# A change to a kernel

A Trainium2 kernel in raw Bass. Each change is traced through the code before it is run; then its result is given, and at the end why.

## The inputs

From the reference program:

~~~python
D_MODEL = 1024
BATCH = 1
SEQ = 256
DEPTH = 2
DEC_BATCH = 1
DEC_SEQ = 32
PAST_LEN = 256
CHUNK = 64
N_AB_LAYERS = (DEPTH + 1) // 2
N_RET_LAYERS = DEPTH // 2
EPS = 1e-6
GLA_HEADS = 4
GLA_DK = 64
GLA_DV = 128
GLA_QK = GLA_HEADS * GLA_DK
A_WIDTH = GLA_HEADS * GLA_DV
GLA_GATE_RANK = 16
GLA_TAU = 16.0
A_COLS = 2 * GLA_QK + A_WIDTH + GLA_GATE_RANK + A_WIDTH
A_SPLITS = [GLA_QK, 2 * GLA_QK, 2 * GLA_QK + A_WIDTH, 2 * GLA_QK + A_WIDTH + GLA_GATE_RANK]
RWKV_HEADS = 8
RWKV_N = 64
B_WIDTH = RWKV_HEADS * RWKV_N
RWKV_DECAY_LORA = 64
RWKV_A_LORA = 64
RWKV_GATE_LORA = 128
RWKV_GN_EPS = 64e-5
B_COLS = 3 * B_WIDTH + RWKV_DECAY_LORA + RWKV_A_LORA + RWKV_GATE_LORA
B_SPLITS = [B_WIDTH, 2 * B_WIDTH, 3 * B_WIDTH, 3 * B_WIDTH + RWKV_DECAY_LORA,
            3 * B_WIDTH + RWKV_DECAY_LORA + RWKV_A_LORA]
RET_HEADS = 4
RET_DK = D_MODEL // RET_HEADS
RET_DV = 2 * D_MODEL // RET_HEADS
RET_QK = RET_HEADS * RET_DK
RET_V = RET_HEADS * RET_DV
D_FF = 2816
~~~

The reference program's inputs, by name, type and shape:

~~~text
x_prompt: float32 [1, 256, 1024]
x_sample: float32 [1, 32, 1024]
state_gla: float32 [1, 1, 4, 64, 128]
state_rwkv: float32 [1, 1, 8, 64, 64]
state_shift: float32 [1, 1, 1, 1792]
state_ret: float32 [1, 1, 4, 256, 512]
norm_mix: float32 [2, 1024]
norm_ffn: float32 [2, 1024]
norm_final: float32 [1024]
ab_w_in: float32 [1, 1024, 3344]
ab_w_out: float32 [1, 1024, 1024]
gla_w_gate2: float32 [1, 16, 256]
gla_b_gate: float32 [1, 256]
gla_norm: float32 [1, 128]
rwkv_mu: float32 [1, 1792]
rwkv_w0: float32 [1, 512]
rwkv_w2: float32 [1, 64, 512]
rwkv_a0: float32 [1, 512]
rwkv_a2: float32 [1, 64, 512]
rwkv_g2: float32 [1, 128, 512]
rwkv_k_k: float32 [1, 512]
rwkv_k_a: float32 [1, 512]
rwkv_r_k: float32 [1, 8, 64]
rwkv_gn_g: float32 [1, 512]
rwkv_gn_b: float32 [1, 512]
ret_w_in: float32 [1, 1024, 6144]
ret_gn_g: float32 [1, 2048]
ret_gn_b: float32 [1, 2048]
ret_w_out: float32 [1, 2048, 1024]
ffn_w1: float32 [1, 1024, 2816]
ffn_w3: float32 [1, 1024, 2816]
ffn_w2: float32 [1, 2816, 1024]
moe_router: float32 [1, 1024, 8]
moe_w1: float32 [1, 8, 1024, 2816]
moe_w3: float32 [1, 8, 1024, 2816]
moe_w2: float32 [1, 8, 2816, 1024]
~~~

## The kernel

This version passes the check below. Parts that the changes do not touch are left out, as marked.

~~~python
from contextlib import ExitStack
import numpy as np
import concourse.bass as bass
from concourse import mybir
from concourse.alu_op_type import AluOpType as ALU
ACT = mybir.ActivationFunctionType
F32 = mybir.dt.float32
I32 = mybir.dt.int32
AX_X = mybir.AxisListType.X
P = 128
D, KD = 1024, 8
TP, TS = 256, 32
T = TP + TS
C = 32
NCH = T // C
GROUPS = [(0, 128), (128, 128), (256, 32)]
# ... lines 17 to 23 left out
RINGX = 11
# ... lines 25 to 35 left out
def const_array():
# ... lines 37 to 61 left out
    last = np.array([255, 127, 31])
# ... lines 63 to 73 left out
VEC = {}
_n = 0
for _name, _w in ROWS:
    if _name == "ret_gn_g":
        _n = P
    VEC[_name] = (_n, _w)
    _n += _w
NVEC = _n
class Tally:
    def __init__(self, sem, name=""):
        self.sem, self.name, self.base, self.k, self.i, self.per = sem, name, 0, 0, None, 0
    def enter(self, i, per):
        self.base, self.k, self.i, self.per = self.base + self.k, 0, i, per
    def leave(self, n):
        assert self.k in (0, self.per), (self.name, self.k, self.per)
        self.base, self.k, self.i = self.base + self.per * n, 0, None
    def value(self, d=0):
        v = self.base + self.k + d
        return v if self.i is None else self.i * self.per + v
    def low(self, d=0):
        return self.base + self.k + d
    def made(self, ins, n=1):
        ins.then_inc(self.sem, n)
        self.k += n
        return ins
    def wait(self, eng, d=0):
        eng.wait_ge(self.sem, self.value(d))
    def next(self, eng, n=1):
        self.k += n
        eng.wait_ge(self.sem, self.value())
    def link(self, eng, ins):
        self.made(ins)
        eng.wait_ge(self.sem, self.value())
SEMAPHORES = """
    unit_used slot_free ret_stored rounds_known squares square_sums normed in_const in_rows vec_turned in_x
    x_copied x_turned first_block in_lora ga_block gate_in gate_blocks lora_in gate_out lora_out lora_mixed
    gla_evac gla_feats gla_scores gla_turned gla_vt gla_kx gla_updates gla_masked gla_states gla_o gla_osq
# ... lines 111 to 123 stand in the diff
RW_PER = dict(unit_used=3, rw_evac=3, rw_ksq=1, rw_ksum=1, rw_state_in=1, rw_state_turned=1, rw_feats=1, rw_turned=3,
              rw_plain=1, rw_state_put=1, rw_tok=3, rw_bkx=3, rw_scores=3, rw_scored=3, rw_q=1, rw_squared=12, rw_power=12,
              rw_grow=12, rw_grown=12, rw_akv=1, rw_x=1, rw_gh=1, rw_ghs=1, rw_mn=3, rw_z=1, rw_yi=1, rw_mns=3, rw_step=8,
              rw_state=9, rw_zs=1, rw_ys=1, rw_final=1, rw_y=1, rw_mean=1, rw_ysq=1, rw_var=1, rw_read=1, rw_kroot=1,
              rw_yis=1, rw_out=1, rw_centred=1, rw_root=1, dve_chain=17)
FFN_PER = dict(unit_used=6, first_block=6, ffn_made=6, ffn_silu=6)
DOWN_PER = dict(unit_used=3)
RET_PER = dict(unit_used=6, first_block=6, ret_done=1, ret_evac=12, ret_vturned=1, ret_rotated=1, ret_kturned=1, ret_scores=1,
               ret_vtok=1, ret_ktok=1, ret_att=1, ret_state_in=16, ret_o=1, ret_states=1, ret_stated_p=1, ret_stated_s=1, ret_osb=1, ret_mean=1,
               ret_osq=1, ret_var=1, ret_centred=1, ret_root=1, ret_buffer=1, dve_chain=5)
X_PER = dict(x_give=1, x_taken=1, x_h=1, x_read=11, slot_free=33, x_y=1, x_added=8, x_out=8, x_silu=11)
def program(nc, a, o):
    with ExitStack() as ctx:
        layer0 = ExitStack()
        def sb(name, shape, where=ctx, dt=F32):
            return where.enter_context(nc.sbuf_tensor(name, shape, dt))
        ps = ctx.enter_context(nc.psum_tensor("ps", [P, 8, 512], F32))
        sem = {}
# ... lines 142 to 145 left out
        ring = sb("ring", [P, RING, KD * 256])
        const = sb("const", [P, const_layout()[1]])
        rows = sb("rows", [P, 2, P])
        vec = sb("vec", [P, NVEC])
        omka = sb("omka", [P, 4])
        xT = sb("xT", [P, KD, T])
        hT = sb("hT", [P, KD, T])
        yT = sb("yT", [P, KD, T])
        rstd = sb("rstd", [P, 2, T])
        w_router = sb("w_router", [P, KD, NEXP])
        def K(name, lo=0, n=None):
            at, w = const_layout()[0][name]
            return const[:, at + lo:at + (w if n is None else lo + n)]
        def V(name, j=0, n=1):
            return vec[:, VEC[name][0] + j:VEC[name][0] + j + n]
        epsb = sb("epsb", [P, 8])
        def eps(e):
            return epsb[:, (EPS, 64e-5, None, 1e-5).index(e):][:, 0:1]
# ... lines 164 to 224 left out
        R = ExitStack()
        yR = sb("yR", [P, 16, T], R)
        rqk = sb("rqk", [P, 4, T], R)
        rvf = sb("rvf", [P, 4, T], R)
        rgf = sb("rgf", [P, 4, T], R)
        rrot = sb("rrot", [P, 4, T], R)
        rrt = sb("rrt", [P, 4, T], R)
        rqs = sb("rqs", [P, 2, TS], R)
        rV = sb("rV", [P, 3, 512], R)
        rK = sb("rK", [P, 3, 256], R)
        ratt = sb("ratt", [P, 416], R)
        ro = sb("ro", [P, 4, T], R)
        rosq = sb("rosq", [P, 4, T], R)
        rS0 = sb("rS0", [P, 2, 512], R)
        rS = sb("rS", [P, 2, 2, 512], R)
# ... lines 240 to 264 left out
        W1, W3, W2, W_RET, W_RETO = (a[n][0].rearrange("(k p) n -> p k n", p=P) for n in ("ffn_w1", "ffn_w3", "ffn_w2", "ret_w_in", "ret_w_out"))
# ... lines 266 to 272 left out
        def _(sp):
            used = Tally(sem["unit_used"], "unit_used")
            unit = [0, None, 0]
            def load(parts):
                sent, i, per = unit
                if sent >= RING or i is not None:
                    need = max(sent - RING + 1, 1)
                    sp.wait_ge(sem["unit_used"], need if i is None else i * per + need)
                slot = sent % RING
                for n, (dst, src) in enumerate(parts):
                    sp.dma_start(dst(slot), src).then_inc(arrived[slot], 16)
                unit[0] += 1
            def columns(w, c0, n, k0=0):
                return [(lambda s: ring[:, s, 0:KD * n].rearrange("p (k n) -> p k n", k=KD), w[:, k0:k0 + KD, bass.ds(c0, n)])]
            load(columns(W_IN, LORA, 256))
            with sp.Fori(0, 2) as i:
                unit[1:] = [i, 6]
                for c in (QA, KA):
                    load(columns(W_IN, i * 128 + c, 128))
                for c in (VA, VA + 128, OGA, OGA + 128):
                    load(columns(W_IN, i * 256 + c, 128))
            unit[:] = [unit[0] + 6, None, 0]
            with sp.Fori(0, 4) as i:
                unit[1:] = [i, 3]
                for c in (RB, KB, VB):
                    load(columns(W_IN, i * 128 + c, 128))
            unit[:] = [unit[0] + 9, None, 0]
            for j in range(4):
                load(columns(W_OUT, 256 * j, 256))
            for j in range(2):
                load(columns(W1, 256 * j, 256))
                load(columns(W3, 256 * j, 256))
            with sp.Fori(0, 3) as i:
                unit[1:] = [i, 18 // 3]
                for q in range(3):
                    load(columns(W1, i * 768 + (512 + 256 * q), 256))
                    load(columns(W3, i * 768 + (512 + 256 * q), 256))
            unit[:] = [unit[0] + 12, None, 0]
            def down(k, half):
                return [(lambda s: ring[:, s, 0:1024].rearrange("p (k n) -> p k n", k=2), W2[:, k, 512 * half:512 * half + 512])]
            for half in range(2):
                load(down(slice(0, 2), half))
                with sp.Fori(0, 3) as i:
                    unit[1:] = [i, 3]
                    for q in range(3):
# ... lines 318 to 333 stand in the diff
            with sp.Fori(0, count_rounds(sp)) as r:
                with sp.Fori(0, NEXP) as e:
                    turn = r * NEXP + e
                    for k in range(33):
                        sp.wait_ge(sem["slot_free"], turn * 33 + (k + 1))
                        if k < 22:
                            w = X3 if k % 2 else X1
                            dst = xring[:, k % RINGX, :].rearrange("p (k n) -> p k n", k=KD)
                            src = w[bass.ds(e, 1), :, :, 256 * (k // 2):256 * (k // 2) + 256][0]
                        else:
                            dst = xring[:, k % RINGX, :].rearrange("p (k n) -> p k n", k=2)
                            src = X2[bass.ds(e, 1), :, 2 * (k - 22):2 * (k - 22) + 2, :][0]
                        sp.dma_start(dst, src).then_inc(x_arrived[k % RINGX], 16)
        @block.tensor
        def _(pe):
            t = {n: Tally(s, n) for n, s in sem.items()}
            unit = [0, None, 0]
            def take():
                k, i, per = unit
                v = 16 * (k // RING + 1)
                pe.wait_ge(arrived[k % RING], v if i is None else i * (16 * per // RING) + v)
                unit[0] += 1
                return k % RING
            def gemm(out, slot, c0, width, rhs, start=True, stop=True, ks=KD, m=P):
                w = ring[:, slot, 0:ks * width].rearrange("p (k n) -> p k n", k=ks)
                for k in range(ks):
                    ins = nc.tensor.matmul(out, w[:, k, c0:c0 + m], rhs[:, k, :], start=start and k == 0, stop=stop and k == ks - 1)
                return ins
            def enter(i, per, units):
                for n, p in per.items():
                    t[n].enter(i, p)
                unit[1:] = [i, units]
            def leave(n, per):
                for name in per:
                    t[name].leave(n)
                unit[0] += (n - 1) * unit[2]
                unit[1:] = [None, 0]
# ... lines 371 to 373 left out
                    ins = nc.tensor.matmul(ps[:, 7, 0:T], K("ones"), yT[:, k, :], start=k == 0, stop=k == KD - 1)
# ... lines 375 to 378 left out
            nc.tensor.transpose(ps[:, 0, 0:99], rows[0:99, 0, :], K("ident")[0:99, 0:99])
# ... lines 380 to 385 left out
                    ins = nc.tensor.transpose(ps[:, 2 + k % 4, g0:g0 + n], xrow[0:n, g, k * P:(k + 1) * P], K("ident")[0:n, 0:n])
# ... lines 387 to 410 left out
            t["lora_out"].wait(pe)
            with pe.Fori(0, 2) as i:
                enter(i, GLA_PER, 6)
                for b in range(6):
                    if b >= 2:
                        t["gla_evac"].wait(pe, b - 1)
# ... lines 417 to 425 left out
                t["gla_evac"].wait(pe)
                for g, (g0, n) in enumerate(GROUPS):
                    for j, src in enumerate((gf[:, 3, g0:g0 + n], gx[:, 2, g0:g0 + n], gx[:, 3, g0:g0 + n])):
                        ins = nc.tensor.transpose(ps[0:n, 4 + g, j * P:(j + 1) * P], src, K("ident"))
# ... lines 430 to 452 left out
                nc.tensor.matmul(ps[:, 3, 0:T], K("ones"), go[:, 0, :], start=True, stop=True)
# ... lines 454 to 456 left out
            with pe.Fori(0, 4) as i:
                enter(i, RW_PER, 3)
                for b in range(3):
                    if b == 2:
                        t["rw_evac"].wait(pe, 1)
# ... lines 462 to 471 left out
                        ins = nc.tensor.transpose(ps[0:n, 5 + g, j * P:(j + 1) * P], src[:, g0:g0 + n], K("ident"))
                    t["rw_turned"].made(ins)
                t["rw_evac"].wait(pe)
# ... lines 475 to 522 left out
                for g, (g0, n) in enumerate(GROUPS):
                    for h in range(2):
                        b, c0 = ((1, 0), (1, 256), (0, 0))[g]
# ... lines 526 to 561 left out
                    ins = nc.tensor.transpose(ps[:, 2 + s2, 0:P], rst[:, slot, :], K("ident"))
# ... lines 563 to 570 left out
            t["shifts_turned"].made(nc.tensor.transpose(ps[0:28, 0, 0:P], shiftb[:, :, :].rearrange("p s j -> p (s j)"), K("ident")))
            t["mixed"].next(pe)
            for j in range(4):
                s = take()
                for c in range(2):
                    b = 2 * j + c
                    if b >= 4:
                        pe.wait_ge(sem["abo_added"], b - 3)
                    ins = gemm(ps[:, 1 + b % 4, 0:T], s, 128 * c, 256, yT)
                    t["unit_used" if c else "first_block"].made(ins)
            pe.wait_ge(sem["abo_added"], 8)
            norm()
            def ffn_up(first):
                for b in range(4):
                    if not first:
                        t["ffn_silu" if b < 2 else "ffn_made"].next(pe)
                    if b % 2 == 0:
                        s = take()
                    t["unit_used" if b % 2 else "first_block"].made(gemm(ps[:, b, 0:T], s, 128 * (b % 2), 256, hT))
            ffn_up(True)
            ffn_up(False)
            with pe.Fori(0, 3) as i:
                enter(i, FFN_PER, 6)
                for q in range(3):
                    ffn_up(False)
            leave(3, FFN_PER)
            def ffn_down(k, half, first, last):
                s = take()
                w = ring[:, s, 0:1024].rearrange("p (k n) -> p k n", k=2)
                for x in range(2):
                    for n in range(4):
                        ins = nc.tensor.matmul(ps[:, 4 - 4 * half + n, 0:T], w[:, x, n * P:(n + 1) * P], gT[:, k + x, :],
                                               start=first and x == 0, stop=last and x == 1)
                t["unit_used"].made(ins)
                return ins
            t["ffn_made"].next(pe, 2)
            for half in range(2):
                ffn_down(0, half, True, False)
                with pe.Fori(0, 3) as i:
                    enter(i, DOWN_PER, 3)
                    for q in range(3):
                        ffn_down(i * 6 + (2 + 2 * q), half, False, False)
                leave(3, DOWN_PER)
# ... lines 614 to 646 stand in the diff
                    c = slice(j * P, (j + 1) * P)
                    nc.tensor.matmul(ps[:, 4 + j, 0:256], rV[:, 0, c], ratt[:, 0:256], start=True, stop=False, skip_group_check=True)
                    nc.tensor.matmul(ps[:, 4 + j, 128:256], rV[:, 1, c], ratt[:, 256:384], start=False, stop=True, skip_group_check=True)
                    nc.tensor.matmul(ps[:, 4 + j, 256:T], rV[0:TS, 2, c], ratt[0:TS, 384:416], start=True, stop=False, skip_group_check=True)
# ... lines 651 to 684 stand in the diff
                for k in range(KD):
                    ins = nc.tensor.matmul(ps[0:n, 0, 8 * g:8 * g + 8], hT[:, k, g0:g0 + n], w_router[:, k, :], start=k == 0, stop=k == KD - 1)
                if g == 0:
                    t["slot_free"].made(ins, RINGX)
            t["logits"].made(ins)
            for g, (g0, n) in enumerate(GROUPS):
                for k in range(KD):
                    ins = nc.tensor.transpose(ps[0:n, 1 + 2 * g + k // 4, (k % 4) * P:(k % 4 + 1) * P], hT[:, k, g0:g0 + n], K("ident"))
            t["frames_turned"].made(ins)
            t["picked"].next(pe)
            for g, (g0, n) in enumerate(GROUPS):
                for g2 in range(g):
                    nc.tensor.matmul(ps[0:n, 7, 8 * g:8 * g + 8], K("ones", 0, n), pick[:, g2, 0:NEXP], start=g2 == 0, stop=False)
                nc.tensor.matmul(ps[0:n, 7, 8 * g:8 * g + 8], K("before", 0, n)[0:n], pick[0:n, g, 0:NEXP], start=g == 0, stop=True)
            for g, (g0, n) in enumerate(GROUPS):
                ins = nc.tensor.matmul(ps[:, 7, 32:40], K("ones")[0:n], pick[0:n, g, 0:NEXP], start=g == 0, stop=g == 2)
            t["placed"].made(ins)
            pe.wait_ge(sem["rounds_known"], 1)
            pe.wait_ge(sem["frames_tok"], 1)
            def gather():
                for k in range(KD):
                    for g, (g0, n) in enumerate(GROUPS):
                        ins = nc.tensor.matmul(ps[:, 4 + k // 4, (k % 4) * CAP:(k % 4 + 1) * CAP], htok[0:n, g, k * P:(k + 1) * P], take_f[0:n, g, :], start=g == 0, stop=g == 2)
                t["x_taken"].made(ins)
            def scatter(k):
                if k >= 2:
                    t["x_added"].next(pe)
                t["x_out"].made(nc.tensor.matmul(ps[:, 4 + k % 2, 0:T], yx[:, k * P:(k + 1) * P], giveT[:, :], start=True, stop=True))
            t["x_give"].next(pe)
            gather()
            n_rounds = count_rounds(pe)
            with pe.Fori(0, n_rounds) as r:
# ... lines 717 to 742 left out
                        ins = nc.tensor.transpose(ps[0:CAP, 2, g0:g0 + n], give_f[0:n, g, :], K("ident", 0, n)[0:n])
# ... lines 744 to 761 left out
            pe.wait_ge(sem["x_ready"], 4)
# ... lines 763 to 765 left out
                    ins = nc.tensor.transpose(ps[0:n, 1 + 2 * g + k // 4, (k % 4) * P:(k % 4 + 1) * P], hT[:, k, g0:g0 + n], K("ident"))
                t["y_turned"].made(ins)
        @block.scalar
        def _(act):
            t = {n: Tally(s, n) for n, s in sem.items()}
            A = nc.scalar.activation
            def enter(i, per):
                for n, p in per.items():
                    t[n].enter(i, p)
            def leave(n, per):
                for name in per:
                    t[name].leave(n)
# ... lines 778 to 781 left out
                t["roots"].made(A(rstd[:, 0, :], ps[:, 7, 0:T], ACT.Sqrt, bias=eps(EPS), scale=1.0 / D))
# ... lines 783 to 790 left out
            act.dma_start(const[:, :], a["const"]).then_inc(sem["in_const"], 16)
            for g in range(2):
                act.dma_start(xrow[:, g, :], a["x_prompt"][0, g * P:(g + 1) * P, :]).then_inc(sem["in_x"], 16)
            act.dma_start(xrow[0:TS, 2, :], a["x_sample"][0]).then_inc(sem["in_x"], 16)
# ... lines 795 to 802 left out
            act.wait_ge(sem["eps_set"], 1)
# ... lines 804 to 807 left out
            act.wait_ge(sem["x_copied"], KD)
            t["squares"].made(A(yT[:, :, :], xT[:, :, :], ACT.Square))
            t["square_sums"].next(act)
            t["roots"].made(A(rstd[:, 0, :], ps[:, 7, 0:T], ACT.Sqrt, bias=eps(EPS), scale=1.0 / D))
# ... lines 812 to 842 left out
            with act.Fori(0, 2) as i:
# ... lines 844 to 850 left out
                t["gla_evac"].wait(act)
# ... lines 852 to 863 left out
            with act.Fori(0, 4) as i:
# ... lines 865 to 893 left out
                t["rw_yis"].made(A(ryi[:, :], ps[:, 6, 0:T], ACT.Copy))
                t["rw_final"].next(act)
                A(rw_out[0:64, i, :, :], ps[0:64, 2:4, 0:64], ACT.Copy)
                t["rw_out"].made(A(rw_out[64:128, i, :, :], ps[64:128, 2:4, 64:P], ACT.Copy))
                t["rw_centred"].next(act)
                t["rw_ysq"].made(A(rt[:, 1, :], rt[:, 0, :], ACT.Square))
                t["rw_var"].next(act)
                t["rw_root"].made(A(rt[:, 2, :], ps[:, 1, 0:T], ACT.Sqrt, bias=eps(64e-5), scale=1.0 / 64))
                t["rw_read"].next(act)
            leave(4, RW_PER)
            t["shifts_turned"].next(act)
            t["shifts_out"].made(A(shifto[:, :], ps[0:28, 0, 0:P], ACT.Copy))
            act.wait_ge(sem["abo_added"], 8)
            norm(1)
            t["first_block"].k += 4
            t["unit_used"].k += 4
            def ffn_up(first):
                for b in range(2):
                    t["unit_used" if b else "first_block"].next(act)
                    if not first:
                        t["ffn_made"].next(act)
                    t["ffn_silu"].made(A(fsil[:, b, :], ps[:, b, 0:T], ACT.Silu))
                t["unit_used"].k += 1
                t["first_block"].k += 1
            ffn_up(True)
            ffn_up(False)
            with act.Fori(0, 3) as i:
                enter(i, FFN_PER)
                for q in range(3):
                    ffn_up(False)
            leave(3, FFN_PER)
# ... lines 925 to 951 stand in the diff
            t["logits_centred"].next(act)
            for g, (g0, n) in enumerate(GROUPS):
                ins = A(prob[0:n, g, :], prob[0:n, g, :], ACT.Exp)
            t["logits_exp"].made(ins)
            t["frames_turned"].next(act)
            for g, (g0, n) in enumerate(GROUPS):
                ins = A(htok[0:n, g, :], ps[0:n, 1 + 2 * g:3 + 2 * g, :].rearrange("p a n -> p (a n)"), ACT.Copy)
            t["frames_tok"].made(ins)
            act.wait_ge(sem["rounds_known"], 1)
            t["slot_free"].k = RINGX
            def keep_frames():
                for x in range(2):
                    ins = A(hx[:, 4 * x:4 * x + 4, :], ps[:, 4 + x, 0:4 * CAP].rearrange("p (k n) -> p k n", k=4), ACT.Copy)
                t["x_h"].made(ins)
            t["x_taken"].next(act)
            keep_frames()
            with act.Fori(0, count_rounds(act)) as r:
                with act.Fori(0, NEXP) as e:
                    enter(r * NEXP + e, X_PER)
                    for j in range(KF // 2):
                        t["slot_free"].next(act)
                        if j >= 2:
                            t["x_read"].next(act)
                        t["x_silu"].made(A(xsil[:, j % 2, :], ps[:, 2 * (j % 2), 0:2 * CAP], ACT.Silu))
                        t["slot_free"].k += 1
                    t["x_read"].k += 2
                    t["x_taken"].next(act)
                    A(giveT[:, :], ps[0:CAP, 2, 0:T], ACT.Copy)
                    keep_frames()
                    t["slot_free"].next(act, 11)
                    A(yx[:, 0:512], ps[0:CAP, 6, :], ACT.Copy)
                    t["x_y"].made(A(yx[:, 512:D], ps[0:CAP, 7, :], ACT.Copy))
            norm(4)
            for g, (g0, n) in enumerate(GROUPS):
# ... lines 986 to 988 left out
                act.wait_ge(sem["y_copied"], g + 1)
                act.dma_start(o[0][0, g0:g0 + n, :] if g < 2 else o[1][0], ytok[0:n, g, :]).then_inc(sem["y_stored"], 16)
            act.wait_ge(sem["y_stored"], 16 * 3)
        @block.vector
        def _(dve):
            t = {n: Tally(s, n) for n, s in sem.items()}
            v = nc.vector
            def enter(i, per):
                for n, p in per.items():
                    t[n].enter(i, p)
            def leave(n, per):
                for name in per:
                    t[name].leave(n)
            def link(ins):
                t["dve_chain"].link(dve, ins)
            def tt(out, x, y, op=ALU.mult):
                return v.tensor_tensor(out, x, y, op)
            def stt(out, x, s, y, op0, op1):
                return v.scalar_tensor_tensor(out=out, in0=x, scalar=s, in1=y, op0=op0, op1=op1)
# ... lines 1008 to 1039 left out
            t["gate_out"].wait(dve)
# ... lines 1041 to 1047 left out
            for j in range(2):
                b = chunks(gz[:, 0, j, :])
                last = b[:, :, C - 1:C].to_broadcast([P, NCH, C])
# ... lines 1051 to 1062 left out
            with dve.Fori(0, 2) as i:
# ... lines 1064 to 1079 left out
                for g, b in ((0, 7), (1, 4), (2, 5)):
                    t["gla_updates"].next(dve)
                    for c in range(GROUPS[g][1] // C):
                        cc = 4 * g + c
                        src, dst = (cc, cc + 1) if cc < 8 else (9, 10)
# ... lines 1085 to 1102 left out
            with dve.Fori(0, 4) as i:
# ... lines 1104 to 1141 left out
                for g, (g0, n) in enumerate(GROUPS):
                    t["rw_scores"].next(dve)
                    mask = K("strict_incl_t")[0:n].rearrange("p (a t) -> p a t", a=2)[:, :, 0:n]
                    for h in range(2):
                        src = ps[0:n, 2 + 2 * g + h, :].rearrange("p (b a t) -> p b a t", b=2, a=2)[:, :, :, 0:n]
                        dst = rsc[0:n, g, h, :, :].rearrange("p b (a t) -> p b a t", a=2)[:, :, :, 0:n]
# ... lines 1148 to 1150 left out
                t["rw_scored"].wait(dve)
# ... lines 1152 to 1154 left out
                t["rw_q"].wait(dve)
                for level in range(1, 5):
# ... lines 1157 to 1160 left out
                    t["rw_grown"].wait(dve)
                for g, (g0, n) in enumerate(GROUPS):
                    nch, c0 = n // C, g0 // C
# ... lines 1164 to 1171 left out
                t["rw_mns"].wait(dve)
# ... lines 1173 to 1188 left out
                t["rw_centred"].wait(dve)
# ... lines 1190 to 1195 left out
                t["rw_read"].made(tt(yT[:, bass.ds(i + 4, 1), :], rt[:, 0:1, :], gv[:, bass.ds(i, 1), :]))
            leave(4, RW_PER)
            t["mixed"].made(v.memset(epsb[:, 4:5], 0.0))
            for b in range(8):
                t["unit_used" if b % 2 else "first_block"].k += 1
                dve.wait_ge(sem["first_block"], 2 + b // 2)
                if b % 2:
                    dve.wait_ge(sem["unit_used"], 1 + 12 + 12 + b // 2 + 1)
                ins = tt(xT[:, b, :], ps[:, 1 + b % 4, 0:T], xT[:, b, :], ALU.add)
                t["abo_added"].made(ins)
            t["x_ready"].made(v.memset(epsb[:, 4:5], 0.0))
            norm(1)
            t["first_block"].k = 1 + 4
            t["unit_used"].k, t["unit_used"].base = 29, 0
            def ffn_up(pair):
                t["first_block"].k += 1
                t["unit_used"].k += 1
                for b in range(2):
                    t["ffn_silu"].next(dve)
                    t["unit_used" if b else "first_block"].next(dve)
                    t["ffn_made"].made(tt(gT[:, bass.ds(pair * 2 + b, 1), :], fsil[:, b:b + 1, :], ps[:, 2 + b:3 + b, 0:T]))
            ffn_up(0)
            ffn_up(1)
            with dve.Fori(0, 3) as i:
                enter(i, FFN_PER)
                for q in range(3):
                    ffn_up(i * 3 + (2 + q))
            leave(3, FFN_PER)
            for half in range(2):
                t["unit_used"].next(dve, 11)
                for n in range(4):
# ... lines 1227 to 1236 stand in the diff
                tmp = rrt[:, :, :].rearrange("p (a b) t -> p a b t", a=2)
                tt(rot[:, :, 0], qk[:, :, 0], cs)
                tt(rot[:, :, 1], qk[:, :, 1], cs)
                tt(tmp[:, :, 0], qk[:, :, 1], sn)
                link(tt(tmp[:, :, 1], qk[:, :, 0], sn))
# ... lines 1242 to 1284 stand in the diff
            t["logits"].next(dve)
            for g, (g0, n) in enumerate(GROUPS):
                ins = v.tensor_reduce(small[0:n, g:g + 1], ps[0:n, 0, 8 * g:8 * g + 8], AX_X, ALU.max)
            link(ins)
            for g, (g0, n) in enumerate(GROUPS):
                ins = v.tensor_scalar(prob[0:n, g, :], ps[0:n, 0, 8 * g:8 * g + 8], small[0:n, g:g + 1], None, ALU.subtract)
            t["logits_centred"].made(ins)
            t["logits_exp"].next(dve)
            for g, (g0, n) in enumerate(GROUPS):
                ins = v.tensor_reduce(small[0:n, 3 + g:4 + g], prob[0:n, g, :], AX_X, ALU.add)
            link(ins)
            for g, (g0, n) in enumerate(GROUPS):
                ins = v.reciprocal(small[0:n, 6 + g:7 + g], small[0:n, 3 + g:4 + g])
            link(ins)
            for g, (g0, n) in enumerate(GROUPS):
                ins = v.tensor_scalar(prob[0:n, g, :], prob[0:n, g, :], small[0:n, 6 + g:7 + g], None, ALU.mult)
# ... lines 1301 to 1314 left out
            for g, (g0, n) in enumerate(GROUPS):
                ins = tt(pick[0:n, g, 0:NEXP], pick[0:n, g, 0:NEXP], gate[0:n, g, :], ALU.add)
                tt(small[0:n, 9 + g:10 + g], top[0:n, g, 0:1], top[0:n, g, 1:2], ALU.add)
            t["picked"].made(v.memset(epsb[:, 4:5], 0.0))
            t["picked"].wait(dve)
# ... lines 1320 to 1334 left out
            t["rounds_known"].wait(dve)
            t["slot_free"].k = RINGX
            def take(e):
                for g, (g0, n) in enumerate(GROUPS):
                    ins = v.tensor_scalar(take_f[0:n, g, :], K("cols", 0, CAP)[0:n], place[0:n, g, bass.ds(e, 1)], pick[0:n, g, bass.ds(e, 1)], ALU.is_equal, ALU.mult)
                return ins
            def add(k):
# ... lines 1342 to 1348 left out
            with dve.Fori(0, n_rounds) as r:
                with dve.Fori(0, NEXP) as e:
                    enter(r * NEXP + e, X_PER)
                    t["x_taken"].wait(dve)
# ... lines 1353 to 1366 left out
                ins.then_inc(sem["places_moved"], 1)
                dve.wait_ge(sem["places_moved"], r + 1)
# ... lines 1369 to 1376 left out
        def _(pool):
# ... lines 1378 to 1380 left out
            pool.wait_ge(sem["shifts_out"], 1)
            for s2, (og, orw, osh) in enumerate(((o[2], o[3], o[4]), (o[6], o[7], o[8]))):
                pool.dma_start(og[0, 0].rearrange("(q h) k v -> (h k) q v", q=2), gla_out[:, :, s2, :]).then_inc(sem["stored"], 16)
                pool.dma_start(orw[0, 0].rearrange("(q h) v k -> (h v) q k", q=4), rw_out[:, :, s2, :]).then_inc(sem["stored"], 16)
                pool.dma_start(osh[0, 0].rearrange("a (j p) -> (a j) p", p=P), shifto[14 * s2:14 * s2 + 14, :]).then_inc(sem["stored"], 16)
            pool.wait_ge(sem["normed"], 3)
            pool.dma_start(rS0[:, :, :], a["state_ret"][0, 0, 0].rearrange("(x k) v -> k x v", x=2)).then_inc(sem["ret_state_in"], 16)
            pool.sem_inc(sem["ret_buffer"], 1)
            def store(i):
                for s2, dst in enumerate((o[5], o[9])):
                    pool.dma_start(dst[0, 0, bass.ds(i, 1)][0].rearrange("(x k) v -> k x v", x=2), rS[:, s2, :, :]).then_inc(sem["ret_stored"], 16)
            with pool.Fori(0, 3) as i:
                pool.wait_ge(sem["ret_stated_p"], i + 1)
                pool.wait_ge(sem["ret_stated_s"], i + 1)
                store(i)
                pool.wait_ge(sem["ret_o"], i + 1)
                pool.dma_start(rS0[:, :, :], a["state_ret"][0, 0, bass.ds(i + 1, 1)][0].rearrange("(x k) v -> k x v", x=2)).then_inc(sem["ret_state_in"], 16)
                pool.wait_ge(sem["ret_stored"], i * 32 + 32)
                pool.sem_inc(sem["ret_buffer"], 1)
            pool.wait_ge(sem["ret_stated_p"], 4)
            pool.wait_ge(sem["ret_stated_s"], 4)
            store(3)
            pool.wait_ge(sem["stored"], 16 * 6)
# ... lines 1404 to 1406 left out
def kernel(**inputs):
# ... lines 1408 to 1411 left out
    for name, value in inputs.items():
        arr = np.ascontiguousarray(value)
        arrays[f"in_{name}"] = arr
        args[name] = nc.dram_tensor(f"in_{name}", arr.shape, F32, kind="ExternalInput").ap()
    arrays["in_const"] = const_array()
    args["const"] = nc.dram_tensor("in_const", arrays["in_const"].shape, F32, kind="ExternalInput").ap()
# ... lines 1418 to 1421 left out
~~~

## The check

Each version is built for the chip and then run in the instruction-level simulator with its race detector on. The run must end, and the outputs must be finite and agree with the reference within bounds. A version can fail by a data race, a semaphore race, a deadlock, NaN or inf, wrong values, a read of memory that it has not written, or a refusal by the build. The simulator fills memory that was never written with NaN and refuses most reads of bytes that still belong to an earlier tile.

## Change 1, to the kernel above

~~~diff
--- before.py
+++ after.py
@@ -111,13 +111,13 @@
     gla_osum gla_read rw_evac rw_ksq rw_ksum rw_state_in rw_state_turned rw_feats rw_turned rw_plain
     rw_state_put rw_tok rw_bkx rw_scores rw_scored rw_q rw_squared rw_power rw_grown rw_grow rw_akv rw_x rw_gh
     rw_ghs rw_mn rw_z rw_yi rw_mns rw_state rw_step rw_zs rw_ys rw_final rw_y rw_mean rw_ysq rw_var rw_read
-    shifts_turned mixed abo_added ffn_silu ffn_made ffn_added ret_done ret_evac ret_vturned ret_rotated
-    ret_kturned ret_scores ret_vtok ret_ktok ret_att ret_state_in ret_o ret_states ret_stated_p ret_stated_s
-    ret_osb ret_mean ret_osq ret_var reto_added logits frames_turned picked placed frames_tok x_taken x_added
-    x_out x_give x_h x_read x_y x_ready y_turned roots eps_set lora_raw lora_shifted act_chain gate_log
+    shifts_turned mixed abo_added ffn_silu ffn_made ffn_added ret_osb ret_mean ret_osq ret_var ret_evac
+    ret_root ret_vturned ret_rotated ret_kturned ret_scores ret_vtok ret_ktok ret_states ret_att ret_state_in
+    ret_o ret_stated_p ret_stated_s reto_added ret_done logits frames_turned picked placed frames_tok x_taken
+    x_added x_out x_give x_h x_read x_y x_ready y_turned roots eps_set lora_raw lora_shifted act_chain gate_log
     gate_sums gate_exps decay_sums decay_exps gla_og gla_root rw_kroot rw_yis rw_out rw_centred rw_root
-    shifts_out ret_buffer ret_centred ret_root logits_centred logits_exp x_silu y_copied y_stored dve_chain
-    places_moved stored
+    shifts_out ret_centred ret_buffer logits_centred logits_exp x_silu y_copied y_stored dve_chain places_moved
+    stored
 """
 GLA_PER = dict(unit_used=6, gla_evac=6, gla_feats=1, gla_scores=1, gla_turned=3, gla_vt=3, gla_kx=3, gla_updates=3,
                gla_masked=1, gla_states=1, gla_o=1, gla_osq=1, gla_osum=1, gla_read=1, gla_og=1, gla_root=1, dve_chain=12)
@@ -318,16 +318,20 @@
                         load(down(bass.ds(i * 6 + (2 + 2 * q), 2), half))
                 unit[:] = [unit[0] + 6, None, 0]
                 load(down(slice(20, 22), half))
-            with sp.Fori(0, 4) as i:
+            def head(h):
+                for c in (0, 1024):
+                    load(columns(W_RET, h(256) + c, 256))
+                for c in (2048, 2304, 4096, 4352):
+                    load(columns(W_RET, h(512) + c, 256))
+            head(lambda w: 0)
+            with sp.Fori(0, 3) as i:
                 unit[1:] = [i, 6]
-                for c in (0, 1024):
-                    load(columns(W_RET, i * 256 + c, 256))
-                for c in (2048, 2304, 4096, 4352):
-                    load(columns(W_RET, i * 512 + c, 256))
-            unit[:] = [unit[0] + 18, None, 0]
-            for j in range(4):
+                head(lambda w: i * w + w)
+            unit[:] = [unit[0] + 12, None, 0]
+            for half in range(2):
                 for kh in range(2):
-                    load(columns(W_RETO, 256 * j, 256, KD * kh))
+                    for j in (2 * half, 2 * half + 1):
+                        load(columns(W_RETO, 256 * j, 256, KD * kh))
             sp.wait_ge(sem["slot_free"], RINGX)
             sp.wait_ge(sem["ret_stored"], 32 * 4)
             sp.wait_ge(sem["rounds_known"], 1)
@@ -614,33 +618,56 @@
                 ffn_down(20, half, False, True)
             pe.wait_ge(sem["ffn_added"], 8)
             norm()
-            with pe.Fori(0, 4) as i:
-                enter(i, RET_PER, 6)
+            def ret_mean():
+                t["ret_osb"].next(pe)
+                for j in range(4):
+                    ins = nc.tensor.matmul(ps[:, 7, 0:T], K("ones"), ro[:, j, :], start=j == 0, stop=j == 3)
+                t["ret_mean"].made(ins)
+            def ret_var():
+                t["ret_osq"].next(pe)
+                for j in range(4):
+                    ins = nc.tensor.matmul(ps[:, 6, 0:T], K("ones"), rosq[:, j, :], start=j == 0, stop=j == 3)
+                t["ret_var"].made(ins)
+            def head(first):
                 for b in range(12):
-                    if b == 0:
-                        t["ret_done"].wait(pe, 1)
-                    if b >= 4:
-                        t["ret_evac"].wait(pe, b - 3)
+                    if b >= 2:
+                        t["ret_evac"].wait(pe, b - 1)
                     if b % 2 == 0:
                         s = take()
-                    t["unit_used" if b % 2 else "first_block"].made(gemm(ps[:, b % 4, 0:T], s, 128 * (b % 2), 256, hT))
-                t["ret_evac"].next(pe, 12)
-                for g, (g0, n) in enumerate(GROUPS):
-                    for j in range(4):
-                        ins = nc.tensor.transpose(ps[0:n, 4 + g, j * P:(j + 1) * P], rvf[:, j, g0:g0 + n], K("ident"))
-                t["ret_vturned"].made(ins)
-                t["ret_rotated"].next(pe)
-                for g, (g0, n) in enumerate(GROUPS):
-                    for j in range(2):
-                        ins = nc.tensor.transpose(ps[0:n, g // 2, (2 * (g % 2) + j) * P:(2 * (g % 2) + j + 1) * P], rrot[:, 2 + j, g0:g0 + n], K("ident"))
-                t["ret_kturned"].made(ins)
-                for out, ks, qs in ((ps[:, 2, 0:256], slice(0, 128), slice(0, 256)), (ps[:, 3, 0:128], slice(128, 256), slice(128, 256)),
-                                    (ps[0:TS, 3, 128:160], slice(TP, T), slice(TP, T))):
-                    for j in range(2):
-                        ins = nc.tensor.matmul(out, rrot[:, 2 + j, ks], rrot[:, j, qs], start=j == 0, stop=j == 1)
-                t["ret_scores"].made(ins)
+                    t["unit_used" if b % 2 else "first_block"].made(gemm(ps[:, b % 2, 0:T], s, 128 * (b % 2), 256, hT))
+                    if b == 1 and not first:
+                        ret_mean()
+                    if b == 3 and not first:
+                        ret_var()
+                    if b == 8:
+                        t["ret_evac"].wait(pe, 8)
+                        if not first:
+                            t["ret_root"].next(pe)
+                        for g, (g0, n) in enumerate(GROUPS):
+                            for j in range(4):
+                                ins = nc.tensor.transpose(ps[0:n, 4 + g, j * P:(j + 1) * P], rvf[:, j, g0:g0 + n], K("ident"))
+                        t["ret_vturned"].made(ins)
+                        t["ret_rotated"].next(pe)
+                        for g, (g0, n) in enumerate(GROUPS):
+                            for j in range(2):
+                                ins = nc.tensor.transpose(ps[0:n, 2 + g // 2, (2 * (g % 2) + j) * P:(2 * (g % 2) + j + 1) * P], rrot[:, 2 + j, g0:g0 + n], K("ident"))
+                        t["ret_kturned"].made(ins)
+                    if b == 9:
+                        for out, ks, qs in ((ps[:, 7, 0:256], slice(0, 128), slice(0, 256)), (ps[:, 7, 256:384], slice(128, 256), slice(128, 256)),
+                                            (ps[0:TS, 7, 384:416], slice(TP, T), slice(TP, T))):
+                            for j in range(2):
+                                ins = nc.tensor.matmul(out, rrot[:, 2 + j, ks], rrot[:, j, qs], start=j == 0, stop=j == 1)
+                        t["ret_scores"].made(ins)
                 t["ret_vtok"].next(pe)
                 t["ret_ktok"].next(pe)
+                for x in range(2):
+                    c = slice(x * P, (x + 1) * P)
+                    nc.tensor.matmul(ps[:, 2 + x, :], rK[:, 0, c], rV[:, 0, :], start=True, stop=False)
+                    nc.tensor.matmul(ps[:, 2 + x, :], rK[:, 1, c], rV[:, 1, :], start=False, stop=True)
+                t["ret_evac"].next(pe, 12)
+                for x in range(2):
+                    ins = nc.tensor.matmul(ps[:, x, :], rK[0:TS, 2, x * P:(x + 1) * P], rV[0:TS, 2, :], start=True, stop=True)
+                t["ret_states"].made(ins)
                 t["ret_att"].next(pe)
                 t["ret_state_in"].next(pe, 16)
                 for j in range(4):
@@ -651,34 +678,28 @@
                     for x in range(2):
                         ins = nc.tensor.matmul(ps[:, 4 + j, 256:T], rS0[:, x, c], rqs[:, x, :], start=False, stop=x == 1, skip_group_check=True)
                 t["ret_o"].made(ins)
-                for x in range(2):
-                    c = slice(x * P, (x + 1) * P)
-                    nc.tensor.matmul(ps[:, x, :], rK[:, 0, c], rV[:, 0, :], start=True, stop=False)
-                    nc.tensor.matmul(ps[:, x, :], rK[:, 1, c], rV[:, 1, :], start=False, stop=True)
-                    ins = nc.tensor.matmul(ps[:, 2 + x, :], rK[0:TS, 2, c], rV[0:TS, 2, :], start=True, stop=True)
-                t["ret_states"].made(ins)
                 t["ret_stated_p"].next(pe)
                 t["ret_stated_s"].next(pe)
-                t["ret_osb"].next(pe)
-                for j in range(4):
-                    ins = nc.tensor.matmul(ps[:, 0, 0:T], K("ones"), ro[:, j, :], start=j == 0, stop=j == 3)
-                t["ret_mean"].made(ins)
-                t["ret_osq"].next(pe)
-                for j in range(4):
-                    ins = nc.tensor.matmul(ps[:, 1, 0:T], K("ones"), rosq[:, j, :], start=j == 0, stop=j == 3)
-                t["ret_var"].made(ins)
-                t["ret_done"].k += 1
-            leave(4, RET_PER)
-            t["ret_done"].wait(pe, 1)
-            for j in range(4):
+            head(True)
+            with pe.Fori(0, 3) as i:
+                enter(i, RET_PER, 6)
+                head(False)
+            leave(3, RET_PER)
+            for half in range(2):
                 for kh in range(2):
-                    s = take()
-                    for c in range(2):
-                        b = 2 * j + c
-                        if b >= 4 and kh == 0:
-                            pe.wait_ge(sem["reto_added"], b - 3)
-                        ins = gemm(ps[:, 3 + b % 4, 0:T], s, 128 * c, 256, yR[:, KD * kh:KD * kh + KD, :], start=kh == 0, stop=kh == 1)
-                        t["unit_used" if c else "first_block"].made(ins)
+                    for j in (2 * half, 2 * half + 1):
+                        s = take()
+                        for c in range(2):
+                            b = 2 * j + c
+                            if b >= 4 and kh == 0:
+                                pe.wait_ge(sem["reto_added"], b - 3)
+                            ins = gemm(ps[:, b % 4, 0:T], s, 128 * c, 256, yR[:, KD * kh:KD * kh + KD, :], start=kh == 0, stop=kh == 1)
+                            t["unit_used" if c else "first_block"].made(ins)
+                        if j == 0 and kh == 0:
+                            ret_mean()
+                        if j == 1 and kh == 0:
+                            ret_var()
+                            t["ret_done"].wait(pe, 1)
             pe.wait_ge(sem["reto_added"], 8)
             norm()
             for g, (g0, n) in enumerate(GROUPS):
@@ -925,27 +946,39 @@
             act.wait_ge(sem["ffn_added"], 8)
             norm(2)
             t["unit_used"].k += 22
-            with act.Fori(0, 4) as i:
-                enter(i, RET_PER)
-                t["ret_done"].wait(act, 1)
+            def ret_squares():
+                t["ret_centred"].next(act)
+                t["ret_osq"].made(A(rosq[:, :, :], ro[:, :, :], ACT.Square))
+            def ret_root():
+                t["ret_var"].next(act)
+                t["ret_root"].made(A(rstd[:, 0, :], ps[:, 6, 0:T], ACT.Sqrt, bias=eps(1e-5), scale=1.0 / 512))
+            def head(first):
                 for b in range(12):
+                    if b == 8 and not first:
+                        t["ret_done"].next(act)
                     t["unit_used" if b % 2 else "first_block"].next(act)
                     dst = (rqk, rvf, rgf)[b // 4][:, b % 4, :]
-                    t["ret_evac"].made(A(dst, ps[:, b % 4, 0:T], ACT.Silu if b >= 8 else ACT.Copy))
-                t["ret_vturned"].next(act)
-                A(rV[:, 0:2, :], ps[:, 4:6, :], ACT.Copy)
-                t["ret_vtok"].made(A(rV[0:TS, 2, :], ps[0:TS, 6, :], ACT.Copy))
+                    t["ret_evac"].made(A(dst, ps[:, b % 2, 0:T], ACT.Silu if b >= 8 else ACT.Copy))
+                    if b == 1 and not first:
+                        ret_squares()
+                    if b == 3 and not first:
+                        ret_root()
+                    if b == 8:
+                        t["ret_vturned"].next(act)
+                        A(rV[:, 0:2, :], ps[:, 4:6, :], ACT.Copy)
+                        t["ret_vtok"].made(A(rV[0:TS, 2, :], ps[0:TS, 6, :], ACT.Copy))
+                t["ret_states"].next(act)
+                t["ret_buffer"].next(act)
+                t["ret_stated_p"].made(A(rS[:, 0, :, :], ps[:, 2:4, :], ACT.Copy))
                 t["ret_o"].next(act)
                 t["ret_osb"].made(A(ro[:, :, :], ps[:, 4:8, 0:T], ACT.Copy))
-                t["ret_states"].next(act)
-                t["ret_buffer"].next(act)
-                t["ret_stated_p"].made(A(rS[:, 0, :, :], ps[:, 0:2, :], ACT.Copy))
-                t["ret_centred"].next(act)
-                t["ret_osq"].made(A(rosq[:, :, :], ro[:, :, :], ACT.Square))
-                t["ret_var"].next(act)
-                t["ret_root"].made(A(rstd[:, 0, :], ps[:, 1, 0:T], ACT.Sqrt, bias=eps(1e-5), scale=1.0 / 512))
-                t["ret_done"].k += 1
-            leave(4, RET_PER)
+            head(True)
+            with act.Fori(0, 3) as i:
+                enter(i, RET_PER)
+                head(False)
+            leave(3, RET_PER)
+            ret_squares()
+            ret_root()
             act.wait_ge(sem["reto_added"], 8)
             norm(3)
             act.wait_ge(sem["ret_stored"], 32 * 4)
@@ -1227,10 +1260,23 @@
                     t["ffn_added"].made(tt(xT[:, 4 * half + n, :], ps[:, 4 - 4 * half + n, 0:T], xT[:, 4 * half + n, :], ALU.add))
             t["x_ready"].made(v.memset(epsb[:, 4:5], 0.0))
             norm(2)
-            t["ret_done"].made(v.memset(epsb[:, 4:5], 0.0))
-            with dve.Fori(0, 4) as i:
-                enter(i, RET_PER)
-                t["ret_evac"].next(dve, 8)
+            def ret_norm(h):
+                t["ret_mean"].next(dve)
+                t["ret_osb"].next(dve)
+                t["ret_centred"].made(stt(ro[:, :, :], ps[:, 7, 0:T].unsqueeze(1).to_broadcast([P, 4, T]), -1.0 / 512, ro[:, :, :], ALU.mult, ALU.add))
+                t["ret_root"].next(dve)
+                link(v.reciprocal(rstd[:, 1, :], rstd[:, 0, :]))
+                t["ret_centred"].wait(dve)
+                link(tt(ro[:, :, :], ro[:, :, :], rstd[:, 1, :].unsqueeze(1).to_broadcast([P, 4, T])))
+                for j in range(4):
+                    ins = v.tensor_scalar(ro[:, j, :], ro[:, j, :], vec[:, bass.ds(h(4, VEC["ret_gn_g"][0] + j), 1)],
+                                          vec[:, bass.ds(h(4, VEC["ret_gn_b"][0] + j), 1)], ALU.mult, ALU.add)
+                link(ins)
+                t["ret_done"].made(tt(yR[:, bass.ds(h(4, 0), 4), :], ro[:, :, :], rgf[:, :, :]))
+            def head(h, last):
+                if last is not None:
+                    ret_norm(last)
+                t["ret_evac"].next(dve, 4)
                 cs, sn = (K(x).unsqueeze(1).to_broadcast([P, 2, T]) for x in ("cos", "sin"))
                 qk = rqk[:, :, :].rearrange("p (a b) t -> p a b t", a=2)
                 rot = rrot[:, :, :].rearrange("p (a b) t -> p a b t", a=2)
@@ -1242,43 +1288,39 @@
                 tt(rot[:, :, 0], rot[:, :, 0], tmp[:, :, 0], ALU.subtract)
                 link(tt(rot[:, :, 1], rot[:, :, 1], tmp[:, :, 1], ALU.add))
                 c0 = const_layout()[0]["ret_q"][0]
-                dec = const[:, bass.ds(i * 32 + c0, 32)].unsqueeze(1).to_broadcast([P, 2, TS])
+                dec = const[:, bass.ds(h(32, c0), 32)].unsqueeze(1).to_broadcast([P, 2, TS])
                 t["ret_rotated"].made(tt(rqs[:, :, :], rrot[:, 0:2, TP:T], dec))
-                t["ret_evac"].k += 4
                 t["ret_kturned"].next(dve)
                 c0 = const_layout()[0]["ret_k"][0]
                 for g, (g0, n) in enumerate(GROUPS):
-                    ins = v.tensor_scalar(rK[0:n, g, :], ps[0:n, g // 2, 256 * (g % 2):256 * (g % 2) + 256],
-                                          const[0:n, bass.ds(i + (c0 + 4 * g), 1)], None, ALU.mult)
+                    ins = v.tensor_scalar(rK[0:n, g, :], ps[0:n, 2 + g // 2, 256 * (g % 2):256 * (g % 2) + 256],
+                                          const[0:n, bass.ds(h(1, c0 + 4 * g), 1)], None, ALU.mult)
                 t["ret_ktok"].made(ins)
                 t["ret_scores"].next(dve)
                 c0 = const_layout()[0]["ret_mask"][0]
-                m = [const[:, bass.ds(i * 256 + c0, n)] for n in (256, 128, TS)]
-                tt(ratt[:, 0:256], ps[:, 2, 0:256], m[0])
-                tt(ratt[:, 256:384], ps[:, 3, 0:128], m[1])
-                t["ret_att"].made(tt(ratt[0:TS, 384:416], ps[0:TS, 3, 128:160], const[0:TS, bass.ds(i * 256 + c0, TS)]))
+                m = [const[:, bass.ds(h(256, c0), n)] for n in (256, 128)]
+                tt(ratt[:, 0:256], ps[:, 7, 0:256], m[0])
+                tt(ratt[:, 256:384], ps[:, 7, 256:384], m[1])
+                t["ret_att"].made(tt(ratt[0:TS, 384:416], ps[0:TS, 7, 384:416], const[0:TS, bass.ds(h(256, c0), TS)]))
+                t["ret_evac"].next(dve, 8)
                 t["ret_states"].next(dve)
+                t["ret_state_in"].next(dve, 16)
                 t["ret_buffer"].next(dve)
                 c0 = const_layout()[0]["ret_q"][0]
-                t["ret_stated_s"].made(stt(rS[:, 1, :, :], rS0[:, :, :], const[:, bass.ds(i * 32 + (c0 + 31), 1)], ps[:, 2:4, :], ALU.mult, ALU.add))
-                t["ret_mean"].next(dve)
-                t["ret_osb"].next(dve)
-                t["ret_centred"].made(stt(ro[:, :, :], ps[:, 0, 0:T].unsqueeze(1).to_broadcast([P, 4, T]), -1.0 / 512, ro[:, :, :], ALU.mult, ALU.add))
-                t["ret_root"].next(dve)
-                link(v.reciprocal(rstd[:, 1, :], rstd[:, 0, :]))
-                t["ret_centred"].wait(dve)
-                link(tt(ro[:, :, :], ro[:, :, :], rstd[:, 1, :].unsqueeze(1).to_broadcast([P, 4, T])))
-                for j in range(4):
-                    ins = v.tensor_scalar(ro[:, j, :], ro[:, j, :], vec[:, bass.ds(i * 4 + (VEC["ret_gn_g"][0] + j), 1)],
-                                          vec[:, bass.ds(i * 4 + (VEC["ret_gn_b"][0] + j), 1)], ALU.mult, ALU.add)
-                link(ins)
-                t["ret_evac"].wait(dve)
-                t["ret_done"].made(tt(yR[:, bass.ds(i * 4, 4), :], ro[:, :, :], rgf[:, :, :]))
-            leave(4, RET_PER)
-            for b in range(8):
-                if b % 2 == 0:
-                    t["unit_used"].next(dve, 2)
-                t["reto_added"].made(tt(xT[:, b, :], ps[:, 3 + b % 4, 0:T], xT[:, b, :], ALU.add))
+                t["ret_stated_s"].made(stt(rS[:, 1, :, :], rS0[:, :, :], const[:, bass.ds(h(32, c0 + 31), 1)], ps[:, 0:2, :], ALU.mult, ALU.add))
+            head(lambda w, c: c, None)
+            t["unit_used"].k += 6
+            with dve.Fori(0, 3) as i:
+                enter(i, RET_PER)
+                head(lambda w, c: i * w + (w + c), lambda w, c: i * w + c)
+            leave(3, RET_PER)
+            ret_norm(lambda w, c: 3 * w + c)
+            for half in range(2):
+                t["unit_used"].next(dve, 2)
+                for b in range(4 * half, 4 * half + 4):
+                    if b % 2 == 0:
+                        t["unit_used"].next(dve, 1)
+                    t["reto_added"].made(tt(xT[:, b, :], ps[:, b % 4, 0:T], xT[:, b, :], ALU.add))
             t["x_ready"].made(v.memset(epsb[:, 4:5], 0.0))
             dve.wait_ge(sem["ret_stored"], 32 * 4)
             norm(3)
~~~

### Trace

1. Hunks in order.
 - SEMAPHORES: the ret_* names are reordered.
 - SP: head 0 is peeled, then `Fori(0, 3)`; W_RETO tiles come in order half, kh, j.
 - PE: gemm banks become 0-1, V transposes stay in 4-6, K transposes use 2-3, scores use 7. States p use 2-3, states s use 0-1, o uses 4-7, mean uses 7, var uses 6. The norm of head h runs inside head h+1. Output gemms use banks 0-3.
 - ACT: squares and root move into the next head after b 1 and b 3; `ret_done` is awaited at b 8; `ret_stated_p` precedes `ret_osb`.
 - DVE: `ret_norm` becomes a function, index lambdas are added, `ret_state_in` is newly awaited, the initial `ret_done` memset is gone, and the `reto_added` waits are regrouped.

2. Names. Every key of `RET_PER` is still in the list, including ret_root, ret_centred and ret_buffer. `ret_stored` stands at the top. Nothing is lost.

3. SP against PE units. SP counts 6 for head 0, then 6 + 12 for the loop: 24. PE traces 6, then 6, and `leave(3)` adds 2 * 6: 24. Column bases are 0 for head 0 and `i * w + w` for i = 0, 1, 2, giving heads 1..3. The output order is (kh0 j0, kh0 j1, kh1 j0, kh1 j1) per half on both sides. Slots match.

4. Tallies in PE. `ret_osb` is untouched in head 0, so the loop waits i+1 = 1, 2, 3 and the tail waits 3+1 = 4. `ret_osq` and `ret_root` follow the same rule in the loop. `ret_evac` has base 12 on entering the loop; at b 2 of i = 0 the wait is 13, and `next(pe, 12)` reaches 24. `ret_done` has k 0, base 3 after leave, and `wait(pe, 1)` gives 4. DVE now makes exactly four: three in the loop and one in the tail. The removed memset is thus matched.

5. Tallies in ACT and DVE. ACT's `ret_done.next` gives i+1. DVE's `ret_evac` is 4 + 8 = 12. DVE links in a trip are 3 in `ret_norm` and 2 in the rotation, so `dve_chain=5` holds at `leave`; head 0 adds 2 to the base. `ret_state_in` waits 16, then 32, 48, 64. DVE's `unit_used` gets 6 by hand and 18 by leave: 24. All asserts see 0 or per.

6. Does the peeled first head start too early without the memset? PE passes `ffn_added` 8, which frees banks 0-7, and then norm(). Part of norm is left out, but `ffn_up(True)` follows an earlier norm() just as directly and reads hT. ACT writes rqk only after `first_block`. That covers it.

7. Banks 0 and 1. Gemm b waits evac b-1, so bank b%2 has been drained of b-2. States s write them only after `ret_evac.next(pe, 12)`; DVE reads them for `ret_stated_s`, which PE awaits before the next head's b 0. Closed by `t["ret_stated_s"].next(pe)`.

8. Banks 2 and 3. K transposes are read by DVE until `ret_ktok`; PE awaits it before states p. ACT reads those, and PE awaits `ret_stated_p` at the head's end.

9. Bank 7, the most shared. Scores are followed by DVE's mask reads up to `ret_att`, which PE awaits before o. ACT copies 4:8 up to `ret_osb`, awaited before the mean. DVE's centring reads the mean. Can the next scores overwrite it? PE waits `ret_root` at b 8, and root follows ret_var, ret_osq and ret_centred. Ordered.

10. Bank 6. The var sums go in after `ret_osb`, ACT's Sqrt reads them, and the V transposes come after `ret_root`. Banks 4 and 5 are free since `ret_osb`; `ret_vtok` precedes o.

11. PSUM flags. In bank 7 three score groups run one after another in disjoint columns, each closed before the next start. The Trainium skill's PSUM page states that a start clears bits, not data, over the bank, so closed results survive. States p alternate 2 then 3, each group finished before the next. In the output, four groups stay open across kh, but each has its own bank.

12. Circular wait? In trip i, PE issues b 0 and b 1, then waits `ret_osb`, already produced by ACT at the end of the previous head. ACT evacuates b 0 and b 1 and waits `ret_centred`; DVE needs only `ret_mean`. ACT squares, then evacuates b 2, 3 and waits `ret_var`, which PE makes after gemm b 3 and osq; gemm 3 needs evac 2 only, done. ACT then evacuates 4..7 and waits `ret_done`, which needs root alone. PE after gemm 8 waits evac 8 (b 7), root and `ret_rotated`; DVE reaches that after done and evac 4. ACT's `ret_vturned` is made before the rotation wait. No cycle so far.

13. End of head. DVE makes `ret_att` before it waits evac 12 and `ret_states`; PE needs vtok, ktok and evac 12 for states. ACT then needs `ret_buffer`, and the pool adds it once store i has landed. The pool's refill of rS0 needs `ret_o` and `ret_stated_s` of the last head. PE's o needs the refill, not the buffer. It drains.

14. SBUF reuse. Is rgf overwritten before head i's product? ACT waits `ret_done` i+1 at b 8, before the first rgf write. ro is rewritten by `ret_osb` later on the same queue, after the same wait. rstd[:, 0] is rewritten at b 3; the old reciprocal preceded the previously awaited `ret_done`. rosq: its last PE reader preceded `ret_root`, then done. rqs is rewritten after `ret_norm` has waited `ret_osb`, hence after o. rrot is free after `ret_scores`; rqk is rewritten only after PE has passed `ret_rotated`. rV and rK follow ret_vturned and ret_kturned of the new head, later PE instructions than the old readers.

15. rS0 reading in DVE now comes before any mean wait. Does anything order it after the load? Yes, `t["ret_state_in"].next(dve, 16)`; the multiple of 16 is the full count, and the next load waits for this reader.

16. DVE read-after-write in `ret_norm`: reciprocal is linked, centring is awaited, the multiply is linked, and so are the four scalings. rgf was covered by evac 12. Operands: `stt` has one PSUM input in both uses, shapes [P,2,512] and [P,4,T].

17. Indices. Head 0 gives c; the loop gives i*w + w + c; `ret_norm` gives i*w + c, and 3*w + c at the end: yR 0, 4, 8, 12. They agree with the heads.

18. Tail. kh 0 reads yR 0..7, heads 0 and 1; PE has passed the fourth `ret_rotated`, which DVE issues after done 3. kh 1 reads 8..15 after done 4. DVE waits 2+1 units for b 0, 1 and one more for b 2, 3: kh1 j0, kh1 j1. Half 1 waits `reto_added` b-3 before reusing bank b%4. PE's half 0 needs no addition, so DVE finishing `ret_norm` first blocks nothing. ACT's last squares and root precede norm(3).

19. Weighing: counts, banks and buffers all close. The riskiest new access is the delayed product with rgf and ro while the next head's evacuations run, closed by `t["ret_done"].next(act)` at b 8; next is bank 7, closed by PE's `ret_root` wait. Only unseen norm lines leave some doubt. The forecast is a pass.

Verdict before the run: it passes the check (chance of passing: 90 in 100).

### Result

The version passed the check.

## Why change 1 passed

A near version failed with a data race:

~~~text
RaceCondition: Single-core race (core 0)
READ(rS0) without proper synchronization with prior op WRITE(rS0) that updates ret_state_in to 16, but this READ only waited on ret_state_in >= 0. The prior op is SDMA packets on SWDGE queue 0 (qPoolDynamic) engines 0,1,2,3,4,5,6,7,8,9,10,11,12,13,14,15 (#6 on engine 0).
Prior Instruction I-5124 :  PL DMACopy wait:S[normed]>=3 out=[dt.float32@rS0_set:[[1024, 128], [512, 2], [1, 512]]] in=[dt.float32@in_state_ret_set:[[512, 128], [65536, 2], [1, 512]]] queue=qPoolDynamic mode=Copy oob_is_err=True cce_op=AluOpType.bypass single_packet=False ant_dge_precooked=False  update:S[ret_state_in]+=16
[cut]
~~~

From that version to this one:

~~~diff
--- before.py
+++ after.py
@@ -700,5 +700,5 @@
                         if j == 1 and kh == 0:
                             ret_var()
-                            t["ret_done"].wait(pe, 4)
+                            t["ret_done"].wait(pe, 1)
             pe.wait_ge(sem["reto_added"], 8)
             norm()
@@ -1275,9 +1275,7 @@
                 t["ret_done"].made(tt(yR[:, bass.ds(h(4, 0), 4), :], ro[:, :, :], rgf[:, :, :]))
             def head(h, last):
-                if last is None:
-                    t["ret_evac"].next(dve, 4)
-                else:
+                if last is not None:
                     ret_norm(last)
-                    t["ret_evac"].next(dve, 4)
+                t["ret_evac"].next(dve, 4)
                 cs, sn = (K(x).unsqueeze(1).to_broadcast([P, 2, T]) for x in ("cos", "sin"))
                 qk = rqk[:, :, :].rearrange("p (a b) t -> p a b t", a=2)
@@ -1307,8 +1305,10 @@
                 t["ret_evac"].next(dve, 8)
                 t["ret_states"].next(dve)
+                t["ret_state_in"].next(dve, 16)
                 t["ret_buffer"].next(dve)
                 c0 = const_layout()[0]["ret_q"][0]
                 t["ret_stated_s"].made(stt(rS[:, 1, :, :], rS0[:, :, :], const[:, bass.ds(h(32, c0 + 31), 1)], ps[:, 0:2, :], ALU.mult, ALU.add))
             head(lambda w, c: c, None)
+            t["unit_used"].k += 6
             with dve.Fori(0, 3) as i:
                 enter(i, RET_PER)
~~~

The easiest place to break was DVE's `ret_stated_s`, which reads `rS0`. In the kernel before the change PE made `ret_states` after `t["ret_state_in"].next(pe, 16)` and `ret_o`, so DVE's wait on `ret_states` implied that the load had landed. Change 1 makes `ret_states` before PE's load wait, which removes that implied order. `ret_buffer` does not replace it: the pool issues the first `dma_start(rS0...)` and then `pool.sem_inc(sem["ret_buffer"], 1)` with no wait on the load.

The added `t["ret_state_in"].next(dve, 16)` restores the order directly, at 16, 32, 48 and 64. The near version lacks it. Its message names the write by I-5124 and a read of `rS0` that waited only for `ret_state_in >= 0`. The reader is not identified; it is likely DVE's `stt`, because PE keeps its own wait.

The rule is that a reader of DMA data must be ordered after the full semaphore increment, unless something else already implies that the data has landed. The message applies it, and the Trainium skill's DMA page states that only the full 16 means all data landed.

The same hunk adds `t["unit_used"].k += 6`. Without it DVE's output waits would be 6 too low; no run shows that fault.

On a chip. No chip run of this version is shown, and a pass in the simulator leaves that open.

The trace in hindsight. The forecast was right. Step 15 decided it: it asked what orders DVE's earlier read of `rS0` after the load and closed it with `t["ret_state_in"].next(dve, 16)`. The near run confirms that this line is needed. Step 19 nevertheless ranked the `rgf`/`ro` product as riskiest and did not list `rS0`.
Two remarks are inexact, and neither changes the forecast. Step 15 says that DVE's `rS0` read "now comes before any mean wait": it already preceded the same head's `ret_mean` wait before the change, and in the loop `ret_norm` waits the previous head's `ret_mean` first. What moved is `ret_states`, which no longer follows PE's load wait. Step 12 calls `ret_osb` already produced when PE waits for it: PE has awaited only `ret_stated_p` and `ret_stated_s`, but ACT makes `ret_osb` next without needing anything more from PE, so there is no cycle. Recounted: 24 units on SP, PE and DVE; 5 links per loop trip; 4 `ret_done` increments; output waits of 3 units and then 1.
Step 6 rested on the left-out lines of norm, as it said, and the slot match of step 3 also needs the unprinted `RING`. The pass settles both doubts for the simulator only.

To carry over. When a producer's semaphore is moved ahead of that producer's own DMA wait, check every other engine that had relied on it for the same buffer. Each such reader needs its own wait for the DMA's full count, unless another wait already implies it.
